# A change to a kernel

A Trainium2 kernel in raw Bass. Each change is traced through the code before it is run; then its result is given, and at the end why.

## The inputs

From the reference program:

~~~python
D_MODEL = 1024
BATCH = 1
SEQ = 1024
DEPTH = 2
CHUNK = 64
N_EVEN = (DEPTH + 1) // 2
N_ODD = DEPTH // 2
RMS_EPS = 1e-6
L2_EPS = 1e-6
F32 = jnp.float32
BRANCH_WIDTH = D_MODEL // 2
MIX_WIDTH = 2 * BRANCH_WIDTH
GDN_HEAD_DIM = 128
GDN_HEADS = BRANCH_WIDTH // GDN_HEAD_DIM
GDN_CONV = 4
SWA_HEAD_DIM = 64
SWA_Q_HEADS = BRANCH_WIDTH // SWA_HEAD_DIM
SWA_KV_HEADS = SWA_Q_HEADS // 4
SWA_KV_WIDTH = SWA_KV_HEADS * SWA_HEAD_DIM
SWA_WINDOW = 128
SWA_WINDOW_CHUNKS = SWA_WINDOW // CHUNK
REL_BUCKETS = 32
REL_MAX_DIST = SWA_WINDOW
S5_GROUP = 16
S5_GROUPS = BRANCH_WIDTH // S5_GROUP
S5_STATE = 64
RWKV_HEAD_DIM = 64
RWKV_HEADS = BRANCH_WIDTH // RWKV_HEAD_DIM
RWKV_DECAY_LORA = 64
RWKV_A_LORA = 64
RWKV_GN_EPS = 64e-5
RWKV_SHIFT_WIDTH = 3 * BRANCH_WIDTH + RWKV_DECAY_LORA + RWKV_A_LORA
EVEN_SIZES = (3 * BRANCH_WIDTH, GDN_HEADS, GDN_HEADS, BRANCH_WIDTH, BRANCH_WIDTH, SWA_KV_WIDTH, SWA_KV_WIDTH, BRANCH_WIDTH)
EVEN_COLS = sum(EVEN_SIZES)
~~~

The reference program's inputs, by name, type and shape:

~~~text
x: float32 [1, 1024, 1024]
even_norm: float32 [1, 1024]
even_w_in: float32 [1, 1024, 3336]
gdn_conv_w: float32 [1, 4, 1536]
gdn_a_log: float32 [1, 4]
gdn_dt_bias: float32 [1, 4]
gdn_out_norm: float32 [1, 128]
swa_q_norm: float32 [1, 64]
swa_k_norm: float32 [1, 64]
swa_sinks: float32 [1, 8]
even_w_out: float32 [1, 1024, 1024]
rel_bias: float32 [32, 8]
odd_norm: float32 [1, 1024]
odd_w_in: float32 [1, 1024, 3200]
s5_lambda_re: float32 [1, 32, 64]
s5_lambda_im: float32 [1, 32, 64]
s5_log_step: float32 [1, 32]
s5_b_re: float32 [1, 32, 64, 16]
s5_b_im: float32 [1, 32, 64, 16]
s5_c_re: float32 [1, 32, 16, 64]
s5_c_im: float32 [1, 32, 16, 64]
s5_d: float32 [1, 512]
s5_w_glu: float32 [1, 512, 1024]
rwkv_mu: float32 [1, 1664]
rwkv_w0: float32 [1, 512]
rwkv_w2: float32 [1, 64, 512]
rwkv_a0: float32 [1, 512]
rwkv_a2: float32 [1, 64, 512]
rwkv_k_k: float32 [1, 512]
rwkv_k_a: float32 [1, 512]
rwkv_r_k: float32 [1, 8, 64]
rwkv_ln_w: float32 [1, 512]
rwkv_ln_b: float32 [1, 512]
odd_w_out: float32 [1, 1024, 1024]
~~~

## The kernel

This version passes the check below. Parts that the changes do not touch are left out, as marked.

~~~python
from contextlib import ExitStack
import math
import numpy as np
import concourse.bass as bass
from concourse import mybir
F32 = mybir.dt.float32
F32R = mybir.dt.float32r
I32 = mybir.dt.int32
ALU = mybir.AluOpType
ACT = mybir.ActivationFunctionType
AX = mybir.AxisListType.X
D, T, P = 1024, 1024, 128
KT = D // P
NT = T // P
W = D // 2
# ... lines 16 to 21 stand in the diff
ODD = dict(u=0, zc=W, r=2 * W, k=3 * W, v=4 * W, wa=5 * W, zd=5 * W + P)
ODD_COLS = 6 * W + P
# ... lines 24 to 27 left out
C_START = C_HOT + 192
C_SUM = C_START + 1024
C_SUM2 = C_SUM + 63
C_PARAM = C_SUM2 + 63
C_ROW = C_PARAM + 6
C_QUARTER = C_ROW + 32
# ... lines 34 to 57 left out
    for at, n, scale, eps in ((0, 8, 1, 64 * RMS_EPS), (8, 2, 1 / 64, RMS_EPS), (10, 4, 128, 128 * L2_EPS), (14, 4, 1, L2_EPS)):
# ... lines 59 to 77 left out
        self.ps = ctx.enter_context(nc.psum_tensor("banks", [P, 8, 512], F32))
    def sem(self, name, kept=False):
        handle = self.nc.alloc_semaphore(name=name)
        if not kept:
            self.taken.append(handle)
        return handle
    def done_sems(self, first, last):
        old, self.taken = self.taken[:first] + self.taken[last:], self.taken[first:last]
        return old
    def old_sems(self):
        old, self.taken = self.taken, []
        return old
    def clear(self, pool, old):
        for handle in old:
            pool.sem_clear(handle)
    def release(self, old):
        for handle in old:
            self.nc.release_semaphore(handle)
    def rounded(self, name, col, shape):
        t = self.nc.alloc_sbuf_tensor_at(name, [P, int(np.prod(shape))], F32R, offset=self.base + 4 * col)
        v = t[:, :]
        if len(shape) == 2:
            v = v.rearrange("p (a b) -> p a b", b=shape[1])
        return v
    def at(self, col, shape, rows=(0, P)):
        n = int(np.prod(shape))
        (lo, area), = [(lo, area) for lo, hi, area in self.areas if lo <= col and col + n <= hi]
        v = area[rows[0]:rows[1], col - lo:col - lo + n]
        if len(shape) == 1:
            return v
        names = "abcd"[:len(shape)]
        return v.rearrange(f"p ({' '.join(names)}) -> p {' '.join(names)}", **{x: s for x, s in zip(names[1:], shape[1:])})
A_CST = 0
A_TABLE = 2400
A_EARLY = 2592
A_MISC = 3200
A_BIG = 4224
A_F = [20608 + 4096 * i for i in range(7)]
A_T = 49280
GDN_INVERT = dict(blocks=A_F[3], lanes=A_F[3] + 1024, scratch=A_F[3] + 2048, corner=A_T + 3100)
# ... lines 118 to 121 left out
        self.eng, self.sem, self.n = eng, sem, 0
# ... lines 123 to 126 left out
def bc(ap, n):
    p, a = ap.shape
    return ap.rearrange("p (a o) -> p a o", o=1).to_broadcast([p, a, n])
# ... lines 130 to 133 left out
def norm_transpose(co, tag, src, gain, ahead, first=None, kept=None, stored=()):
# ... lines 135 to 147 left out
    gained, summed, squared, rooted, inverted, scaled, turned, gained_x, high, low_even, low_odd, one_hot = (
        co.sem(f"{tag}_{x}") for x in ("gain", "summed", "squared", "rooted", "inverted", "scaled", "turned", "gained_x", "high",
                                       "low_even", "low_odd", "one_hot"))
# ... lines 151 to 234 left out
        def _(pool):
            for n in range(0, 2 * NT, 2):
                pool.wait_ge(high, n + 1)
                nc.gpsimd.tensor_tensor(part(xl, n), tmp[n % 4], part(xh, n).bitcast(F32), ALU.subtract).then_inc(low_even, 1)
        @block.tensor
        def _(pe):
            for i in range(NT):
                pe.wait_ge(scaled, i + 1)
                for h in range(2):
                    n = 2 * i + h
                    if n >= 8:
                        pe.wait_ge(gained_x, n - 7)
                    for k in range(4):
                        last = nc.tensor.matmul(co.ps[:, n % 8, k * P:(k + 1) * P], ring[i % deep][:, (4 * h + k) * P:(4 * h + k + 1) * P],
                                                diagonal[i % 4], start=True, stop=True)
                    last.then_inc(turned, 1)
def weight_slot(co, n):
    return co.at(A_F[5] + 1024 * (n % 3), (KT, P))
def project_ahead(co, tag, w, blocks, small=None):
    co.weights_in = [co.sem(f"{tag}_w{i}") for i in range(3)]
    co.small_in = co.sem(f"{tag}_small_in")
    loads = [(weight_slot(co, n), w[:, blocks[n][0]:blocks[n][0] + P].rearrange("(k p) n -> p k n", p=P), co.weights_in[n]) for n in range(3)]
# ... lines 257 to 266 left out
def together(*programs):
    def of(name):
        mine = [program[name] for program in programs if name in program]
        def steps_of(eng):
            steps = [program(eng) for program in mine]
            due = [next(step, NEVER) for step in steps]
            while min(due, default=NEVER) < NEVER:
                i = due.index(min(due))
                yield due[i]
                due[i] = next(steps[i], NEVER)
        return steps_of
    return {name: of(name) for name in ("sync", "tensor", "gpsimd", "scalar", "vector")}
def side_by_side(co, *programs):
    of = lambda name: [program[name] for program in programs if name in program]
    with co.nc.Block() as block:
        @block.sync
        def _(sp):
            in_turn(sp, *of("sync"))
        @block.tensor
        def _(pe):
            in_turn(pe, *of("tensor"))
        @block.gpsimd
        def _(pool):
            in_turn(pool, *of("gpsimd"))
        @block.scalar
        def _(act):
            in_turn(act, *of("scalar"))
        @block.vector
        def _(dve):
            in_turn(dve, *of("vector"))
    for program in programs:
# ... lines 298 to 305 left out
def project(co, tag, w, blocks, conv_w=None, small=None, mu=None, also=None, beside=None, glu=None):
# ... lines 307 to 322 left out
    cw_in, high, low, multiplied, evacuated, convolved, tanhed, finished, pads, dch = (
        co.sem(f"{tag}_{x}") for x in ("cw_in", "high", "low", "multiplied", "evacuated", "convolved", "tanhed", "finished", "pads", "dch"))
# ... lines 325 to 334 left out
    for n, (_, kind, _) in enumerate(blocks):
# ... lines 336 to 346 left out
    banks = lambda b: co.ps[:, b:b + 2, :]
    co.u_spilled, co.finished, co.small_out = spilled, finished, small_out
    co.convolved = convolved
    tmp_of = lambda n: tmp[0 if n in glu_no else post_no.get(n, 0) % 2]
    with nc.Block() as block:
# ... lines 352 to 511 left out
        def _(dve):
# ... lines 513 to 522 left out
            for n, (col, kind, dst) in enumerate(blocks):
# ... lines 524 to 537 left out
                if n in post_no:
# ... lines 539 to 541 left out
                    if kind == "glu":
# ... lines 543 to 547 left out
                        nc.vector.scalar_tensor_tensor(y.rearrange("p (c j) -> p j c", j=SC8), a_, 0.25, t_.rearrange("p (j c) -> p j c", j=SC8),
                                                       ALU.mult, ALU.mult).then_inc(finished, 1)
                    else:
# ... lines 551 to 643 stand in the diff
    rows = slice(32 * b, 32 * b + 32)
    return nc.scalar.activation(dst[rows, first:first + 4, :], store[rows, first:first + 4, 32 * b:32 * b + 32], ACT.Copy)
def invert(co, tag, store, at, first_bank=0, four=False, pace=lambda t: t, paces={}, ready=None, free=None):
# ... lines 647 to 655 left out
    bank = lambda rows, i, s: co.ps[rows, i, :].rearrange("p (m s) -> p m s", s=s)
    pair = [(first_bank + 2 * h * four, first_bank + 2 * h * four + 1) for h in range(2)]
    of_group = lambda g: first_bank + g % (4 if four else 2)
    cleared, chain, x_ready, v_ready, zeroed, x_placed, v_placed, y_made, y_out, z_made, x10_out, z_out, yy_made, yy_out, zz_made, zz_out = (
        co.sem(f"{tag}_{x}") for x in ("cleared", "chain", "x_ready", "v_ready", "zeroed", "x_placed", "v_placed", "y_made", "y_out", "z_made",
                                       "x10_out", "z_out", "yy_made", "yy_out", "zz_made", "zz_out"))
# ... lines 662 to 807 left out
    def finished(eng):
        eng.wait_ge(zz_made, 4)
        eng.wait_ge(zz_out, 4)
    return dict(gpsimd=gpsimd, vector=vector, scalar=scalar, tensor=tensor, finished=finished, made=((zz_made, 4), (zz_out, 4)))
def gdn_invert(co):
    program = invert(co, "gi", co.at(A_F[4], (NT * HG, P)), GDN_INVERT, first_bank=4, four=True, paces=dict(
        gpsimd=lambda t: 16 if t < 30 else 21, vector=lambda t: 14 + t / 10.8 if t < 40 else 21 if t < 50 else 23,
        tensor=lambda t: 19.5 if t < 40 else 20.5 if t < 46 else 21.5 if t < 53 else 22.5, scalar=lambda t: 18 if t < 37 else 20 if t < 42 else 21 if t < 46 else 22), ready=(co.n_sliced, 16), free=(co.n_made, NT))
    finished = program.pop("finished")
    own = program["scalar"]
    def scalar(act):
        yield from own(act)
        yield 23.5
        finished(act)
    program["scalar"] = scalar
    return program
def by_head_of(co, out, rows):
    nc = co.nc
    own = slice(0, 2 * NT * HG)
    return nc.vector.tensor_tensor(out[own, :, :], rows[own, :].bitcast(F32).rearrange("p (o t) -> p o t", o=1).to_broadcast([2 * NT * HG, HG, P]),
                                   bc(co.at(A_CST + C_HEAD, (HG,), (0, 2 * NT * HG)), P), ALU.mult)
# ... lines 829 to 831 left out
def gdn_front(co, a_log, dt_bias):
    nc = co.nc
    k = co.at(A_F[1], (HG, T))
    N, Q, ROW = NT * HG, T // 4, 14
# ... lines 836 to 847 left out
    sq = [co.at(A_F[3] + 1024 * i, (T,)) for i in range(3)]
    rows = co.at(A_F[3] + 3072, (Q,))
    high, low = (co.rounded(f"k_rows_{n}", A_F[3] + 1024 * i, (T,)) for i, n in enumerate(("hi", "lo")))
    scale, eps = (co.at(A_CST + C_PARAM + i, (1,)) for i in range(2))
    own_quarter = co.at(A_CST + C_QUARTER, (4,))
    quarters = [(slice(32 * q, 32 * q + 32), slice(Q * q, Q * q + Q)) for q in range(4)]
# ... lines 854 to 858 left out
    bank = lambda b: co.ps[:, b, :].rearrange("p (h t) -> p h t", h=HG)
    loaded, on_act, on_dve, on_pe, squared, summed, rooted, inverted, high_r, low_r, spread, normed, cumulated, products, decayed, n_made, clipped, sliced, rowed, headed, dch = (
        co.sem(f"gdf_{x}") for x in ("loaded", "on_act", "on_dve", "on_pe", "squared", "summed", "rooted", "inverted", "high_r", "low_r", "spread", "normed",
                                     "cumulated", "products", "decayed", "n_made", "clipped", "sliced", "rowed", "headed", "dch"))
    co.n_sliced, co.n_made = sliced, n_made
    def sync(sp):
        yield 0
        sp.dma_start(dtb, dt_bias.rearrange("(o h) -> o h", o=1).to_broadcast([P, HG])).then_inc(loaded, 16)
        sp.dma_start(alog, a_log.rearrange("(o h) -> o h", o=1).to_broadcast([P, HG])).then_inc(loaded, 16)
# ... lines 868 to 889 left out
        nc.scalar.activation(part, part, ACT.Exp, scale=-1.0).then_inc(on_act, 1)
# ... lines 891 to 899 left out
        for q, (_, of) in enumerate(quarters):
# ... lines 901 to 964 left out
    def vector(dve):
# ... lines 966 to 991 left out
        for q, (_, of) in enumerate(quarters):
# ... lines 993 to 996 left out
        for n in range(HG):
            yield 8 + n // 2
            dve.wait_ge(spread, n + 1)
            v = k[:, n, :].rearrange("p (h t) -> p h t", h=2)
            nc.vector.tensor_tensor(v, v, co.ps[:, 4 + 2 * (n % 2):6 + 2 * (n % 2), :], ALU.mult).then_inc(normed, 1)
# ... lines 1002 to 1004 left out
        for c in range(NT):
            yield 10 + c // 2
            dve.wait_ge(decayed, c + 1)
            dve.wait_ge(products, c + 1)
# ... lines 1009 to 1015 stand in the diff
    rows_in = slice(0, 2 * NT * HG)
    n_st = co.at(A_F[4], (NT * HG, P))
    G = A_BIG + 2112
    qk_at, kt_at, bv_at = ([co.at(G + 1536 * i + 512 * j, (HG, P)) for i in range(2)] for j in range(3))
    decay, grow = ([co.at(G + 3072 + 1024 * j + 512 * i, (HG, P)) for i in range(2)] for j in range(2))
    VN, R, S = co.at(G + 5120, (HG, P)), co.at(A_BIG + 15552, (HG, P)), co.at(A_T + 3072, (HG, P))
    ident, upper = co.at(A_CST + C_ID, (P,)), co.at(A_CST + C_UT0, (P,))
    incl = upper.rearrange("p (o t) -> p o t", o=1).to_broadcast([P, HG, P])
    bank = lambda b: co.ps[:, b, :].rearrange("p (h t) -> p h t", h=HG)
# ... lines 1025 to 1030 left out
    pairs = lambda c: [(2 * c + pair, pair, (2 * pair, 2 * pair + 1)) for pair in range(2)]
# ... lines 1032 to 1043 left out
    def tensor(pe):
        for c in range(-1, NT):
            ct, nt = slice(c * P, (c + 1) * P), slice((c + 1) * P, (c + 2) * P)
            if c >= 0:
# ... lines 1048 to 1058 left out
                for n, pair, heads in pairs(c):
                    pe.wait_ge(resid, 2 * (n + 1))
                    for j, h in enumerate(heads):
                        last = nc.tensor.matmul(second_half(pair)[:, j, :], n_st[:, c * HG + h, :], R[:, h, :], start=True, stop=True)
                    last.then_inc(vn_made, 1)
            if c + 1 < NT:
# ... lines 1065 to 1070 stand in the diff
                for h in range(HG):
                    last = nc.tensor.transpose(bank(3)[:, h, :], k[:, h, nt], ident)
# ... lines 1073 to 1154 left out
    return dict(gpsimd=gpsimd, tensor=tensor, vector=vector, scalar=scalar)
def bias_beside(co, rel_bias, early):
# ... lines 1157 to 1160 left out
    co.skew = nc.dram_tensor("bias_by_query", (heads, 64 * 192), F32, kind="Internal").ap()
# ... lines 1162 to 1165 left out
        loads = early(sp)
# ... lines 1167 to 1178 left out
    def tensor(pe):
        yield 3
        pe.wait_ge(tabled, 16)
        nc.tensor.matmul(co.ps[0:heads, 7, 0:192], rb, co.at(A_CST + C_HOT, (192,), (0, 32)), start=True, stop=True).then_inc(hotted, 1)
    def vector(dve):
        yield 4
        dve.wait_ge(hotted, 1)
        nc.vector.tensor_copy(table, co.ps[0:heads, 7, 0:192]).then_inc(tabulated, 1)
    return dict(sync=sync, tensor=tensor, vector=vector)
def swa_views(co):
    kd = co.at(A_BIG + 8256, (2, T + 64))
    vw = co.at(A_BIG + 8256 + 2176, (16, P))
# ... lines 1191 to 1197 stand in the diff
    qb = co.at(A_F[3], (WB, T))
    sink, no_sink = co.at(A_MISC + 564, (WB,)), co.at(A_MISC + 696, (WB,))
    ident = co.at(A_CST + C_ID, (P,))
# ... lines 1201 to 1205 left out
    moved, padded, vw_turned, vout, doubled, biased, biases = (co.sem(f"swp_{x}") for x in ("moved", "padded", "turned", "vout", "doubled", "biased", "biases"))
    sunk = co.sem("swp_sunk")
    scored, added, maxed, inverted, powered, normed, turned, pt_out, mixed, gated, dch = (
        co.sem(f"swa_{x}") for x in ("scored", "added", "maxed", "inverted", "powered", "normed", "turned", "pt_out", "mixed", "gated", "dch"))
    banks = co.ps[:, 4:4 + C, :].rearrange("p c (h t) -> p (c h) t", h=WB)
    of_chunks = lambda x: x.rearrange("p (c h) -> p c h", c=C)
    per_chunk = lambda x: x.rearrange("p (o h) -> p o h", o=1).to_broadcast([P, C, WB])
# ... lines 1213 to 1222 stand in the diff
        for to, src, sem in ahead:
            sp.dma_start(to, src).then_inc(sem, 16)
    def gpsimd(pool):
        yield -10
# ... lines 1227 to 1244 stand in the diff
                    pe.wait_ge(pt_out, C * (n - 1) + c + 1)
                    for g in range(2):
                        for h in range(2):
                            at = 64 * (WB * c + 2 * g)
                            last = nc.tensor.matmul(co.ps[64 * h:64 * h + 64, 6 + (n - 1) % 2, at:at + P].rearrange("p (b t) -> p b t", b=2),
                                                    vw[:, C * (n - 1) + c, 64 * g:64 * g + 64], pt[(n - 1) % 2][:, WB * c + 2 * g:WB * c + 2 * g + 2, 64 * h:64 * h + 64],
# ... lines 1251 to 1257 stand in the diff
                    pe.wait_ge(padded, 2)
                    pe.wait_ge(doubled, 2)
# ... lines 1260 to 1263 left out
                for c in range(C):
                    for b in range(WB):
                        m = C * (n + 1) + c
                        for h in range(2):
                            own = slice(64 * h, 64 * h + 64)
                            last = nc.tensor.matmul(banks[own, WB * c + b, :], qb[own, b, 64 * m:64 * m + 64],
# ... lines 1270 to 1276 stand in the diff
                    for m in range(WB * c, WB * c + WB):
                        last = nc.tensor.transpose(banks[:, m, :], sc[n % 3][:, m, :], ident)
# ... lines 1279 to 1289 stand in the diff
        nc.vector.tensor_copy(bias0[:, :, 64:P], bias[:, :, 64:P]).then_inc(biases, 1)
# ... lines 1291 to 1307 stand in the diff
                    dve.wait_ge(turned, C * (n - 1))
                if n < 0:
                    nc.vector.tensor_tensor(sc[i][:, 0:WB, :], banks[:, 0:WB, :], bias0, ALU.add).then_inc(dch, 1)
                    link.n += 1
                    nc.vector.tensor_tensor(sc[i][:, WB:2 * WB, :], banks[:, WB:2 * WB, :], bias, ALU.add).then_inc(added, 1)
                    dve.wait_ge(dch, link.n)
                else:
                    nc.vector.tensor_tensor(sc[i].rearrange("p (c h) t -> p c (h t)", c=C), co.ps[:, 4:4 + C, :],
                                            bias.rearrange("p (o h) t -> p o (h t)", o=1).to_broadcast([P, C, WB * P]), ALU.add).then_inc(added, 1)
# ... lines 1317 to 1319 left out
                nc.vector.tensor_tensor(of_chunks(es[i]), per_chunk(sink), of_chunks(nm[i]), ALU.add).then_inc(maxed, 1)
    def scalar(act):
# ... lines 1322 to 1340 stand in the diff
                    act.wait_ge(turned, C * n + c + 1)
                    nc.scalar.activation(pt[n % 2][:, WB * c:WB * c + WB, :], banks[:, WB * c:WB * c + WB, :], ACT.Copy).then_inc(pt_out, 1)
    return dict(sync=sync, gpsimd=gpsimd, tensor=tensor, vector=vector, scalar=scalar)
NORM_PACES = dict(scalar=(0, 0.5, 4, 7), tensor=(3, 8, 10, 11), vector=(1, 2, 5, 7))
FINISH_PACES = dict(scalar=(0, 0, 1, 5, 8, 13), tensor=(0, 4, 7, 11, 13, 17), vector=(0, 0, 5.2, 7, 9, 15.5))
def delta_norm(co, x, gain, gate):
    nc = co.nc
    Q, N = T // 4, WB
    here = A_F[4]
# ... lines 1350 to 1368 stand in the diff
            nc.scalar.activation(high[:, of], rows, ACT.Copy, scale=own_quarter[:, q:q + 1]).then_inc(high_r, 1)
    def tensor(pe):
        yield 4
        for n in range(N):
            pe.wait_ge(squared, n + 1)
            for own, of in quarters:
                last = nc.tensor.matmul(co.ps[own, 6, 0:Q], co.at(A_CST + C_SUM + 31 - n, (32,)), sq[n][:, of], start=n == 0, stop=n == N - 1)
            last.then_inc(summed, 1)
        for n in range(N):
            yield 10.95 + 0.1 * n
            pe.wait_ge(low_r, 4)
            for h in range(2):
                if n >= 1:
                    pe.wait_ge(normed, 2 * n - 1 + h)
                hs = slice(512 * h, 512 * h + 512)
                spreader = co.hot_r[:, n:n + 1].to_broadcast([P, P])
                nc.tensor.matmul(co.ps[:, 6 + h, :], spreader, low[:, hs], start=True, stop=False)
                nc.tensor.matmul(co.ps[:, 6 + h, :], spreader, high[:, hs], start=False, stop=True).then_inc(spread, 1)
    def vector(dve):
        yield 3
# ... lines 1389 to 1394 stand in the diff
        yield 11
        dve.wait_ge(inverted, 1)
        for q, (_, of) in enumerate(quarters):
            dve.wait_ge(high_r, q + 1)
            nc.vector.scalar_tensor_tensor(low[:, of], rows, own_quarter[:, q:q + 1], high[:, of].bitcast(F32), ALU.mult, ALU.subtract).then_inc(low_r, 1)
        for n in range(2, N):
            dve.wait_ge(squared, n + 1)
            nc.vector.tensor_tensor(x[n], x[n], gate[n], ALU.mult).then_inc(gated, 1)
        yield 12
        for n in range(N):
            dve.wait_ge(gated, n + 1)
            for h in range(2):
                hs = slice(512 * h, 512 * h + 512)
                dve.wait_ge(spread, 2 * n + h + 1)
                nc.vector.scalar_tensor_tensor(x[n][:, hs], x[n][:, hs], gain, co.ps[:, 6 + h, :], ALU.mult, ALU.mult).then_inc(normed, 1)
    return dict(scalar=scalar, tensor=tensor, vector=vector), normed
def project_out(co, tag, w, mixed, hi_at, lo_at, res, dst, stored, paces, ready, freed, w_at, rows, early, fetched=False, fetch={}, keep=None, split=(), slots=range(KT)):
# ... lines 1412 to 1429 left out
    summed, squared, rooted, rated = (co.sem(f"{tag}_{x}") for x in ("summed", "squared", "rooted", "rated"))
# ... lines 1431 to 1500 left out
    def vector(dve):
# ... lines 1502 to 1508 left out
        for t in range(NT):
# ... lines 1510 to 1512 left out
            if keep and t < NT - 1:
# ... lines 1514 to 1516 left out
                nc.vector.reciprocal(rs[:, t:t + 1], sd[:, t:t + 1]).then_inc(rated, 1)
    return dict(sync=sync, scalar=scalar, tensor=tensor, vector=vector)
def start(co):
    nc = co.nc
    co.constants_in, co.identity_in, set_ = co.sem("constants"), co.sem("identity"), co.sem("epsilons")
    co.xt = [co.rounded(f"xt_{n}", A_BIG + 8192 * i, (KT, T)) for i, n in enumerate(("hi", "lo"))]
    co.w_parts = [[co.rounded(f"w_{n}{i}", A_F[5] + 3072 + 2048 * m + 1024 * i, (KT, P)) for i in range(2)] for m, n in enumerate(("hi", "lo"))]
    co.small_parts = co.rounded("wsmall_parts", A_EARLY, (KT, 16))
    co.chunk_r = co.rounded("one_chunk", A_MISC + 992, (NT,))
    co.gc_rows = co.rounded("gc_rows", A_MISC + 864, (P,))
    co.gc_by_head = co.rounded("gc_by_head", A_BIG + 7744, (HG, P))
    co.row_parts = [co.rounded(f"rows_{n}", A_T + 1024 * i, (T,)) for i, n in enumerate(("hi", "lo"))]
# ... lines 1529 to 1536 stand in the diff
            for eps, col in co.eps_at.items():
                nc.gpsimd.memset(co.at(col, (1,)), eps).then_inc(set_, 1)
def even_layer(co, a, cst, x, dst):
    nc = co.nc
    q, k, v, qb = ([co.at(A_F[i] + T * b, (T,)) for b in range(WB)] for i in range(4))
    za, zb = ([co.at(A_F[i] + T * b, (T,)) for b in range(WB)] for i in (5, 6))
    kb, vb = co.at(A_BIG + 1088, (T,)), co.at(A_BIG + 64, (T,))
# ... lines 1544 to 1546 left out
    zg = nc.dram_tensor("even_gates", (2 * WB, P, T), F32, kind="Internal").ap()
    blocks += [(EVEN["za"] + P * b, "gate", zg[b]) for b in range(WB)]
    blocks += [(EVEN["zb"] + P * b, "gate", zg[WB + b]) for b in range(WB)]
    kvb = nc.dram_tensor("even_keys", (2, P, T), F32, kind="Internal").ap()
# ... lines 1551 to 1553 left out
    qn, kn, on = (co.at(A_MISC + 560 + i, (1,)) for i in range(3))
    col = lambda ap: ap.rearrange("(p o) -> p o", o=1)
    gains_in = co.sem("gains_in")
    gains = [(qn[0:64], col(a["swa_q_norm"][0]), gains_in), (qn[64:128], col(a["swa_q_norm"][0]), gains_in),
             (kn[0:64], col(a["swa_k_norm"][0]), gains_in), (kn[64:128], col(a["swa_k_norm"][0]), gains_in),
# ... lines 1559 to 1570 stand in the diff
    normed, delta_normed = delta_norm(co, v, on, za)
    side_by_side(co, cleared, normed,
# ... lines 1573 to 1575 left out
    return dict(kept=kept, stored=[(out_stored[i], 16 * len(range(i, NT, 3))) for i in range(3)])
SG, SP, SCH, SC8 = 32, 64, 16, 8
NPAIR = SG // 2
# ... lines 1579 to 1602 left out
        self.before = [[whole[:, 0:2, :], whole[:, 2:4, :]], half]
# ... lines 1604 to 1620 left out
def s5_early(co, a):
    s = co.s5 = S5(co)
    co.s5_loaded, co.b_in, co.d_in = (co.sem(f"s5_{x}", kept=True) for x in ("loaded", "b_in", "d_in"))
    def sync(sp):
        yield 4
        sp.dma_start(s.lam_re, a["s5_lambda_re"][0].rearrange("(a g) p -> g p a", g=2)).then_inc(co.s5_loaded, 16)
        yield 6
        sp.dma_start(s.lam_im, a["s5_lambda_im"][0].rearrange("(a g) p -> g p a", g=2)).then_inc(co.s5_loaded, 16)
        for i, name in enumerate(("re", "im")):
            yield 14 + 2 * i
            sp.dma_start(s.braw[i], a[f"s5_b_{name}"][0].rearrange("(a g) p c -> (g p) a c", g=2)).then_inc(co.b_in, 16)
        yield 18
        for g in range(2):
            sp.dma_start(s.log_step[64 * g:64 * g + 64, :], a["s5_log_step"][0].rearrange("(o a g) -> g o a", o=1, g=2)[g].to_broadcast([64, NPAIR])).then_inc(co.s5_loaded, 16)
        sp.dma_start(s.dcol, a["s5_d"][0].rearrange("(b p) -> p b", p=P)).then_inc(co.d_in, 16)
    return sync
def s5_ahead(co, a):
    co.c_in = co.sem("s5_c_in")
# ... lines 1639 to 1647 left out
    co.r7_loads = 16 * len(ahead)
    (step_out, rates, grown, angles, turned_angles, c_turned, c_taken, bp_made, ck_made, bp_turned, bp_taken, zeroed, k_made, k_out, placed,
     fed, scanned, made, y_out, cubed, tanhed, gelu, high, low, dch, ahead_in) = (co.sem(f"s5_{x}") for x in (
         "step_out", "rates", "grown", "angles", "turned_angles", "c_turned", "c_taken", "bp_made", "ck_made", "bp_turned", "bp_taken",
         "zeroed", "k_made", "k_out", "placed", "fed", "scanned", "made", "y_out", "cubed", "tanhed", "gelu", "high", "low", "dch", "ahead_in"))
# ... lines 1653 to 2012 left out
def clearing(co, at=-2, done=None):
    old = co.old_sems() if done is None else co.done_sems(*done)
    def gpsimd(pool):
        yield at
        co.clear(pool, old)
    return dict(gpsimd=gpsimd, old=old)
# ... lines 2019 to 2260 left out
def r7_state(co, x, base, sems, ready=()):
# ... lines 2262 to 2266 left out
    R, SA = (co.at(A_T + 1536 + 256 * i, (2, P)) for i in range(2))
    S = co.at(A_T + 2048 + 256 * half, (2, P))
    zeroed, turned, tok_out, pairs_made, kept, rs, r_out, solved, sa_out, ys, y_out, grown, added, updated = sems.values()
    N = NT * half
    G = (NT - 1) * half
# ... lines 2272 to 2424 left out
    def sync(sp):
        yield base
        sp.wait_ge(*free)
        for half in range(2):
            x = R7(co, half)
            for j in range(2):
                sp.dma_start(x.zd[:, j, :], gates[WB + x.b0 + j]).then_inc(gates_in, 16)
        sp.wait_ge(gates_in, 16 * 4)
# ... lines 2433 to 2475 left out
    def scalar(act):
        if half:
            yield pace(4)
            act.wait_ge(centred, 1)
            nc.scalar.activation(sq, y, ACT.Square).then_inc(squared, 1)
        yield pace(7)
        act.wait_ge(summed, 1)
        nc.scalar.activation(rs, var, ACT.Sqrt, bias=co.at(co.eps_at[GN_EPS], (1,)), scale=1.0 / 64).then_inc(rooted, 1)
        for j in range(2):
            yield pace(12.4 + (2 if half else 4) * j)
            act.wait_ge(turned, j + 1)
            nc.scalar.activation(yt[j], co.ps[:, first_bank:first_bank + 2, :].rearrange("p h t -> p (h t)"), ACT.Identity, bias=c_("ln_b", j), scale=c_("ln_w", j)).then_inc(mapped, 1)
    def tensor(pe):
        for j in range(2):
            yield pace(10 + 2.5 * j if half else 10 + 5 * j)
            pe.wait_ge(normed, 1)
            if j:
                pe.wait_ge(mapped, 1)
            for c in range(NT):
                last = nc.tensor.transpose(co.ps[:, first_bank + c // 4, (c % 4) * P:(c % 4 + 1) * P], x.kk[:, j, c * P:(c + 1) * P], ident)
            last.then_inc(turned, 1)
    return dict(vector=vector, scalar=scalar, tensor=tensor)
def split_ahead(co, w, rows, mixed, mh, ml, wr, loads, loaded, base):
# ... lines 2499 to 2502 left out
    N = len(mixed)
    def sync(sp):
        yield base + 1
        for k, sem in enumerate(loaded):
            sp.dma_start(wr[k], w[rows[k]:rows[k] + P, :]).then_inc(sem, 16)
        for dst, src in loads:
            sp.dma_start(dst, src).then_inc(fetched, 16)
        sp.wait_ge(fetched, 16 * len(loads))
    def scalar(act):
        for k in range(N):
            yield base + 72.5 + 3 * k
            act.wait_ge(done, k + 1)
            nc.scalar.activation(mh[k], mixed[k], ACT.Copy).then_inc(high_m, 1)
            yield base + 74.5 + 3 * k
            act.wait_ge(loaded[k], 16)
            nc.scalar.activation(wh[:, k, :], wr[k], ACT.Copy).then_inc(high_w, 1)
    def vector(dve):
        for k in range(N):
            yield base + 73.2 + 3 * k
            dve.wait_ge(high_m, k + 1)
            nc.vector.tensor_tensor(ml[k], mixed[k], mh[k].bitcast(F32), ALU.subtract).then_inc(low_m, 1)
            yield base + 75 + 3 * k
            dve.wait_ge(high_w, k + 1)
            nc.vector.tensor_tensor(wl[:, k, :], wr[k], wh[:, k, :].bitcast(F32), ALU.subtract).then_inc(low_w, 1)
# ... lines 2527 to 2595 left out
~~~

## The check

Each version is built for the chip and then run in the instruction-level simulator with its race detector on. The run must end, and the outputs must be finite and agree with the reference within bounds. A version can fail by a data race, a semaphore race, a deadlock, NaN or inf, wrong values, a read of memory that it has not written, or a refusal by the build. The simulator fills memory that was never written with NaN and refuses most reads of bytes that still belong to an earlier tile.

## Change 1, to the kernel above

~~~diff
--- before.py
+++ after.py
@@ -16,6 +16,7 @@
 WB = W // P
 HG = 4
 RMS_EPS, L2_EPS, GN_EPS = 1e-6, 1e-6, 64e-5
+HEAD = W // HG
 EVEN = dict(q=0, k=W, v=2 * W, beta=3 * W, za=3 * W + 2 * HG, qb=4 * W + 2 * HG, kb=5 * W + 2 * HG,
             vb=5 * W + 2 * HG + P, zb=5 * W + 2 * HG + 2 * P)
 EVEN_COLS = 6 * W + 2 * HG + 2 * P
@@ -551,93 +552,87 @@
                         nc.vector.scalar_tensor_tensor(y, t_, 1.0, y, ALU.add, ALU.mult).then_inc(finished, 1)
                 aside.upto(n)
             aside.upto(NB)
-def norm_blocks(co, tag, items, params, fetch=(), ahead=(), late=None, expand=None):
+def swa_norms(co, queries, key, gains, loads, later):
     nc = co.nc
-    old = co.old_sems() if late is not None else []
     R, Q = 32, T // 4
+    items = [(x, gains[0]) for x in queries] + [(key, gains[1])]
+    N = len(items)
     sq = [co.at(A_T + 1024 * i, (T,)) for i in range(3)]
     rows = co.at(A_T + 2048, (Q,))
     high, low = co.row_parts
-    scale, eps = (co.at(A_CST + C_PARAM + 2 * params + i, (1,)) for i in range(2))
-    first_row = np.cumsum([0] + [P // item[1] for item in items]).tolist()
-    hot, pairs = co.hot_r, co.pairs_r
+    scale, eps = (co.at(A_CST + C_PARAM + i, (1,)) for i in range(2))
+    pairs = co.pairs_r
     own_quarter = co.at(A_CST + C_QUARTER, (4,))
     quarters = [(slice(R * q, R * q + R), slice(Q * q, Q * q + Q)) for q in range(4)]
-    N = len(items)
-    paired, squared, summed, rooted, inverted, high_r, low_r, spread, normed, gated, fetched = (co.sem(f"{tag}_{x}") for x in (
-        "paired", "squared", "summed", "rooted", "inverted", "high_r", "low_r", "spread", "normed", "gated", "fetched"))
-    late_in, expanded = co.sem(f"{tag}_late"), co.sem(f"{tag}_expanded")
+    paired, squared, summed, rooted, inverted, high_r, low_r, spread, normed, key_in, value_in, gates_in, other_in, expanded = (co.sem(f"eq_{x}") for x in (
+        "paired", "squared", "summed", "rooted", "inverted", "high_r", "low_r", "spread", "normed", "key_in", "value_in", "gates_in", "other_in", "expanded"))
     hs = [slice(512 * h, 512 * h + 512) for h in range(2)]
-    gates = [n for n, item in enumerate(items) if item[3] is not None]
-    with nc.Block() as block:
-        if fetch or ahead:
-            @block.sync
-            def _(sp):
-                for dst, src, sem in ahead:
-                    sp.dma_start(dst, src).then_inc(sem, 16)
-                if late is not None:
-                    sp.dma_start(*late).then_inc(late_in, 16)
-                for dst, src in fetch:
-                    sp.dma_start(dst, src).then_inc(fetched, 16)
-                if fetch:
-                    sp.wait_ge(fetched, 16 * len(fetch))
-        @block.scalar
-        def _(act):
-            for n, item in enumerate(items):
-                if n >= 3:
-                    act.wait_ge(summed, n - 2)
-                if late is not None and item[0] is late[0]:
-                    act.wait_ge(late_in, 16)
-                nc.scalar.activation(sq[n % 3], item[0], ACT.Square).then_inc(squared, 1)
-            act.wait_ge(summed, N)
-            nc.scalar.activation(rows, co.ps[:, 0, 0:Q], ACT.Sqrt, bias=eps, scale=scale).then_inc(rooted, 1)
-            act.wait_ge(inverted, 1)
-            for q, (_, of) in enumerate(quarters):
-                nc.scalar.activation(high[:, of], rows, ACT.Copy, scale=own_quarter[:, q:q + 1]).then_inc(high_r, 1)
-        @block.gpsimd
-        def _(pool):
-            for n in gates:
-                pool.wait_ge(squared, n + 1)
-                nc.gpsimd.tensor_tensor(items[n][0], items[n][0], items[n][3], ALU.mult).then_inc(gated, 1)
-            co.clear(pool, old)
-        @block.tensor
-        def _(pe):
-            for n, item in enumerate(items):
-                pe.wait_ge(squared, n + 1)
-                at = (C_SUM if item[1] == 128 else C_SUM2) + R - 1 - first_row[n]
-                for own, of in quarters:
-                    last = nc.tensor.matmul(co.ps[own, 0, 0:Q], co.at(A_CST + at, (R,)), sq[n % 3][:, of], start=n == 0, stop=n == N - 1)
-                last.then_inc(summed, 1)
-            pe.wait_ge(paired, 1)
-            pe.wait_ge(low_r, 4)
-            for n, item in enumerate(items):
-                if n >= 3:
-                    pe.wait_ge(normed, n - 2)
-                r = first_row[n]
-                for h in range(2):
-                    out = co.ps[:, 2 + 2 * (n % 3) + h, :]
-                    spreader = pairs[:, r // 2, :] if item[1] == 64 else hot[:, r:r + 1].to_broadcast([P, P])
-                    nc.tensor.matmul(out, spreader, low[:, hs[h]], start=True, stop=False)
-                    last = nc.tensor.matmul(out, spreader, high[:, hs[h]], start=False, stop=True)
-                last.then_inc(spread, 1)
-        @block.vector
-        def _(dve):
-            nc.vector.tensor_copy(pairs.rearrange("p i (m c) -> p (i m) c", c=64), bc(co.at(A_CST + C_ROW, (10,)), 64)).then_inc(paired, 1)
-            if expand is not None:
-                by_head_of(co, *expand).then_inc(expanded, 1)
-            dve.wait_ge(rooted, 1)
-            nc.vector.reciprocal(rows, rows).then_inc(inverted, 1)
-            dve.wait_ge(inverted, 1)
-            for q, (_, of) in enumerate(quarters):
-                dve.wait_ge(high_r, q + 1)
-                nc.vector.scalar_tensor_tensor(low[:, of], rows, own_quarter[:, q:q + 1], high[:, of].bitcast(F32), ALU.mult, ALU.subtract).then_inc(low_r, 1)
-            for n, (x, group, gain, gate) in enumerate(items):
-                dve.wait_ge(spread, n + 1)
-                if gate is not None:
-                    dve.wait_ge(gated, gates.index(n) + 1)
-                v = x.rearrange("p (h t) -> p h t", h=2)
-                nc.vector.scalar_tensor_tensor(v, v, gain, co.ps[:, 2 + 2 * (n % 3):4 + 2 * (n % 3), :], ALU.mult, ALU.mult).then_inc(normed, 1)
-    co.release(old)
+    order = [N - 1] + list(range(N - 1))
+    def sync(sp):
+        yield -30
+        sp.dma_start(*loads[0]).then_inc(key_in, 16)
+        sp.dma_start(*loads[1]).then_inc(value_in, 16)
+        for load in loads[2:]:
+            sp.dma_start(*load).then_inc(gates_in, 16)
+        for load in later:
+            sp.dma_start(*load).then_inc(other_in, 16)
+        yield 200
+        sp.wait_ge(gates_in, 16 * len(loads[2:]))
+        sp.wait_ge(other_in, 16 * len(later))
+    def scalar(act):
+        yield -30
+        for n, (x, _) in enumerate(items):
+            if n >= 3:
+                act.wait_ge(summed, n - 2)
+            if x is key:
+                act.wait_ge(key_in, 16)
+            nc.scalar.activation(sq[n % 3], x, ACT.Square).then_inc(squared, 1)
+        yield -4.5
+        act.wait_ge(summed, N)
+        nc.scalar.activation(rows, co.ps[:, 4, 0:Q], ACT.Sqrt, bias=eps, scale=scale).then_inc(rooted, 1)
+        yield -2.5
+        act.wait_ge(inverted, 1)
+        for q, (_, of) in enumerate(quarters):
+            nc.scalar.activation(high[:, of], rows, ACT.Copy, scale=own_quarter[:, q:q + 1]).then_inc(high_r, 1)
+    def tensor(pe):
+        yield -30
+        for n in range(N):
+            pe.wait_ge(squared, n + 1)
+            for own, of in quarters:
+                last = nc.tensor.matmul(co.ps[own, 4, 0:Q], co.at(A_CST + C_SUM2 + R - 1 - 2 * n, (R,)), sq[n % 3][:, of], start=n == 0, stop=n == N - 1)
+            last.then_inc(summed, 1)
+        for i, n in enumerate(order):
+            yield 0.5 + 1.2 * i
+            if i == 0:
+                pe.wait_ge(paired, 1)
+                pe.wait_ge(low_r, 4)
+            if i >= 2:
+                pe.wait_ge(normed, i - 1)
+            for h in range(2):
+                out = co.ps[:, 4 + 2 * (i % 2) + h, :]
+                nc.tensor.matmul(out, pairs[:, n, :], low[:, hs[h]], start=True, stop=False)
+                last = nc.tensor.matmul(out, pairs[:, n, :], high[:, hs[h]], start=False, stop=True)
+            last.then_inc(spread, 1)
+    def vector(dve):
+        yield -30
+        by_head_of(co, co.gc_by_head, co.gc_rows).then_inc(expanded, 1)
+        nc.vector.tensor_copy(pairs.rearrange("p i (m c) -> p (i m) c", c=64), bc(co.at(A_CST + C_ROW, (10,)), 64)).then_inc(paired, 1)
+        yield -3.5
+        dve.wait_ge(rooted, 1)
+        nc.vector.reciprocal(rows, rows).then_inc(inverted, 1)
+        yield -2
+        dve.wait_ge(inverted, 1)
+        for q, (_, of) in enumerate(quarters):
+            dve.wait_ge(high_r, q + 1)
+            nc.vector.scalar_tensor_tensor(low[:, of], rows, own_quarter[:, q:q + 1], high[:, of].bitcast(F32), ALU.mult, ALU.subtract).then_inc(low_r, 1)
+        for i, n in enumerate(order):
+            yield 1 + 1.2 * i
+            x, gain = items[n]
+            dve.wait_ge(spread, i + 1)
+            v = x.rearrange("p (h t) -> p h t", h=2)
+            nc.vector.scalar_tensor_tensor(v, v, gain, co.ps[:, 4 + 2 * (i % 2):6 + 2 * (i % 2), :], ALU.mult, ALU.mult).then_inc(normed, 1)
+    return dict(sync=sync, scalar=scalar, tensor=tensor, vector=vector, key_normed=(normed, 1), all_normed=(normed, N), value_in=(value_in, 16), gates_in=(gates_in, 16 * len(loads[2:])),
+                expanded=(expanded, 1))
 def strided(ap, at, *dims):
     return bass.AP(ap.tensor, ap.offset + at, [list(ap.ap[0])] + [list(d) for d in dims])
 def diagonal_blocks(nc, dst, store, first, b):
@@ -1009,7 +1004,35 @@
             link(nc.vector.tensor_tensor(scored[c % 2], bank(6 + c % 2), decay[c % 2], ALU.mult))
             nc.vector.tensor_tensor(n_st[:, c * HG:(c + 1) * HG, :], scored[c % 2], strict, ALU.mult).then_inc(n_made, 1)
     return dict(sync=sync, scalar=scalar, tensor=tensor, vector=vector)
-def gdn_state(co):
+def q_sums(co):
+    nc = co.nc
+    q, Q, N = co.at(A_F[0], (HG, T)), T // 4, 2 * HG
+    sq = co.at(A_T + 3356, (T // 2,))
+    squared, summed, kept = (co.sem(f"gdq_{x}") for x in ("squared", "summed", "kept"))
+    def scalar(act):
+        for n in range(N):
+            h, t = n // 2, n % 2
+            yield 15 + 0.5 * n
+            act.wait_ge(co.finished, HG + h + 1)
+            if n:
+                act.wait_ge(summed, n)
+            nc.scalar.activation(sq, q[:, h, 512 * t:512 * t + 512], ACT.Square).then_inc(squared, 1)
+    def tensor(pe):
+        for n in range(N):
+            h, t = n // 2, n % 2
+            yield 15.5 + 0.5 * n
+            pe.wait_ge(squared, n + 1)
+            for i in range(2):
+                own = slice(32 * (2 * t + i), 32 * (2 * t + i) + 32)
+                last = nc.tensor.matmul(co.ps[own, 7, 0:Q], co.at(A_CST + C_SUM + 31 - h, (32,)), sq[:, Q * i:Q * i + Q], start=h == 0, stop=h == HG - 1)
+            last.then_inc(summed, 1)
+    def vector(dve):
+        yield 20.2
+        dve.wait_ge(summed, N)
+        nc.vector.tensor_copy(co.q_squares, co.ps[:, 7, 0:Q]).then_inc(kept, 1)
+    co.q_kept = kept
+    return dict(scalar=scalar, tensor=tensor, vector=vector)
+def gdn_state(co, expanded):
     nc = co.nc
     q, k, v = (co.at(A_F[i], (HG, T)) for i in range(3))
     beta, _, gc, _, ktl, egl, nbe = (co.at(at, (NT * HG,)) for at in gdn_views())
@@ -1065,6 +1088,8 @@
                 yield 10 * c + 4
                 if c >= 0:
                     pe.wait_ge(v_out, c + 1)
+                if c < 0:
+                    pe.wait_ge(*expanded)
                 nc.tensor.matmul(bank(2), co.chunk_r[rows_in, c + 1:c + 2].to_broadcast([2 * NT * HG, P]), co.gc_by_head[rows_in, :, :], start=True, stop=True).then_inc(cumulated, 1)
                 if c >= 0:
                     pe.wait_ge(qkd, c + 1)
@@ -1191,7 +1216,7 @@
     bias = co.at(A_BIG + 8256 + 2176 + 2048, (WB, P))
     bias0 = co.at(A_BIG + 8256 + 2176 + 2048 + 512, (WB, P))
     return kd, vw, bias, bias0
-def swa_attend(co, sinks, zb, ahead):
+def swa_attend(co, sinks, zb, ahead, norms, late):
     nc = co.nc
     kd, vw, bias, bias0 = swa_views(co)
     kb, vbp = co.at(A_BIG + 1088, (T,)), co.at(A_BIG, (T + 64,))
@@ -1213,10 +1238,11 @@
     def sync(sp):
         yield -9
         for h in range(2):
-            sp.dma_start(kd[64 * h:64 * h + 64, 1 - h, 64:], kb[64 - 64 * h:128 - 64 * h, :]).then_inc(moved, 16)
-        for h in range(2):
             slid = co.skew.rearrange("(b h) z -> h b z", h=2)[h][:, 63:63 + 64 * 191].rearrange("b (q x) -> q b x", x=191)
             sp.dma_start(bias[64 * h:64 * h + 64, :, :], slid[:, :, 0:P]).then_inc(biased, 16)
+        sp.wait_ge(*norms["key_normed"])
+        for h in range(2):
+            sp.dma_start(kd[64 * h:64 * h + 64, 1 - h, 64:], kb[64 - 64 * h:128 - 64 * h, :]).then_inc(moved, 16)
         sp.wait_ge(moved, 32)
         sp.wait_ge(biased, 32)
         sp.wait_ge(scored, steps)
@@ -1227,18 +1253,20 @@
         nc.gpsimd.memset(vbp[:, 0:64], 0.0).then_inc(padded, 1)
         nc.gpsimd.memset(kd[:, :, 0:64], 0.0).then_inc(padded, 1)
         for n in range(steps):
-            yield 10 * n + 2
+            yield late + 10 * n + 2
             pool.wait_ge(inverted, n + 1)
             nc.gpsimd.tensor_tensor(sc[n % 3], sc[n % 3], bc(sm[n % 3], P), ALU.mult).then_inc(normed, 1)
     def tensor(pe):
-        yield -9
+        yield late - 9
         pe.wait_ge(padded, 1)
+        pe.wait_ge(*norms["value_in"])
+        pe.wait_ge(*norms["all_normed"])
         for n in range(NC):
             last = nc.tensor.transpose(co.ps[:, 4 + n // 4, (n % 4) * P:(n % 4 + 1) * P], vbp[:, 64 * n:64 * n + P], ident)
         last.then_inc(vw_turned, 1)
         for n in range(-1, steps + 1):
             if n >= 1:
-                yield 10 * n + 1
+                yield late + 10 * n + 1
                 if n >= 3:
                     pe.wait_ge(gated, n - 2)
                 for c in range(C):
@@ -1251,7 +1279,7 @@
                                                     start=True, stop=True)
                 last.then_inc(mixed, 1)
             if n + 1 < steps:
-                yield 10 * n + (2 if n >= 0 else 8)
+                yield late + 10 * n + (2 if n >= 0 else 8)
                 if n < 0:
                     pe.wait_ge(vout, 1)
                     pe.wait_ge(moved, 32)
@@ -1270,7 +1298,7 @@
                                                     kd[own, b // 2, 64 * m:64 * m + P], start=True, stop=True)
                 last.then_inc(scored, 1)
             if 0 <= n < steps:
-                yield 10 * n + 6
+                yield late + 10 * n + 6
                 pe.wait_ge(normed, n + 1)
                 pe.wait_ge(added, min(n + 2, steps))
                 for c in range(C):
@@ -1279,11 +1307,12 @@
                     last.then_inc(turned, 1)
     def vector(dve):
         link = Chain(dve, dch)
-        yield -9
+        yield late - 9
+        dve.wait_ge(*norms["key_normed"])
         for h in range(2):
             nc.vector.tensor_copy(kd[64 * h:64 * h + 64, h, 64:], kb[64 * h:64 * h + 64, :]).then_inc(doubled, 1)
         nc.vector.memset(bias0[:, :, 0:64], NEG).then_inc(biases, 1)
-        yield -2.5
+        yield late - 2.5
         dve.wait_ge(sunk, 32)
         nc.vector.tensor_scalar(no_sink, sink, -1.0, None, ALU.mult).then_inc(biases, 1)
         dve.wait_ge(biased, 32)
@@ -1291,17 +1320,19 @@
         dve.wait_ge(biases, 3)
         for n in range(-1, steps + 1):
             if n >= 1:
-                yield 10 * n + 1
+                yield late + 10 * n + 1
                 dve.wait_ge(mixed, n)
+                if n == 1:
+                    dve.wait_ge(*norms["gates_in"])
                 z = zb[:, :, C * 64 * (n - 1):C * 64 * n].rearrange("p b (c t) -> p b c t", c=C)
                 nc.vector.tensor_tensor(z, z, co.ps[:, 6 + (n - 1) % 2, :].rearrange("p (c b t) -> p b c t", b=WB, c=C), ALU.mult).then_inc(gated, 1)
             if 0 <= n < steps:
-                yield 10 * n + 2
+                yield late + 10 * n + 2
                 dve.wait_ge(powered, C * WB * (n + 1) + n + 1)
                 link(nc.vector.tensor_tensor(sm[n % 3], sm[n % 3], es[n % 3], ALU.add))
                 nc.vector.reciprocal(sm[n % 3], sm[n % 3]).then_inc(inverted, 1)
             if n + 1 < steps:
-                yield 10 * n + (3 if n >= 0 else 8)
+                yield late + 10 * n + (3 if n >= 0 else 8)
                 i = (n + 1) % 3
                 dve.wait_ge(scored, n + 2)
                 if n >= 2:
@@ -1322,19 +1353,19 @@
         yield -10
         for h in range(2):
             act.dma_start(sink[64 * h:64 * h + 64, :], sinks.rearrange("(o b h) -> h o b", o=1, h=2)[h].to_broadcast([64, WB])).then_inc(sunk, 16)
-        yield -7
+        yield late - 7
         act.wait_ge(vw_turned, 1)
         nc.scalar.activation(vw.rearrange("p (b n) d -> p b (n d)", b=4), co.ps[:, 4:8, :], ACT.Copy).then_inc(vout, 1)
         for n in range(-1, steps):
             if n + 1 < steps:
-                yield 10 * n + (6 if n >= 0 else 8)
+                yield late + 10 * n + (6 if n >= 0 else 8)
                 i = (n + 1) % 3
                 act.wait_ge(maxed, n + 2)
                 nc.scalar.activation(es[i], es[i], ACT.Exp).then_inc(powered, 1)
                 for m in range(C * WB):
                     nc.scalar.activation(sc[i][:, m, :], sc[i][:, m, :], ACT.Exp, bias=nm[i][:, m:m + 1], accum_out=sm[i][:, m:m + 1]).then_inc(powered, 1)
             if n >= 0:
-                yield 10 * n + 7
+                yield late + 10 * n + 7
                 if n >= 2:
                     act.wait_ge(mixed, n - 1)
                 for c in range(C):
@@ -1350,19 +1381,18 @@
     sq = [co.at(here + 1024 * i, (T,)) for i in range(N)]
     high, low = (co.rounded(f"eo_rows_{n}", here + 2048 + 1024 * i, (T,)) for i, n in enumerate(("hi", "lo")))
     rows = co.at(here, (Q,))
-    scale, eps = (co.at(A_CST + C_PARAM + 2 + i, (1,)) for i in range(2))
     own_quarter = co.at(A_CST + C_QUARTER, (4,))
     quarters = [(slice(32 * q, 32 * q + 32), slice(Q * q, Q * q + Q)) for q in range(4)]
-    squared, summed, rooted, inverted, high_r, low_r, spread, gated = (
-        co.sem(f"eo_{n}") for n in ("squared", "summed", "rooted", "inverted", "high_r", "low_r", "spread", "gated"))
+    squared, summed, joined, rooted, inverted, high_r, low_r, spread, gated = (
+        co.sem(f"eo_{n}") for n in ("squared", "summed", "joined", "rooted", "inverted", "high_r", "low_r", "spread", "gated"))
     normed = co.sem("eo_normed")
     def scalar(act):
         yield 1
         for n in range(N):
             nc.scalar.activation(sq[n], x[n], ACT.Square).then_inc(squared, 1)
         yield 8
-        act.wait_ge(summed, N)
-        nc.scalar.activation(rows, co.ps[:, 6, 0:Q], ACT.Sqrt, bias=eps, scale=scale).then_inc(rooted, 1)
+        act.wait_ge(joined, 1)
+        nc.scalar.activation(rows, rows, ACT.Sqrt, bias=co.at(co.eps_at[HEAD * RMS_EPS * L2_EPS], (1,)), scale=1.0 / HEAD).then_inc(rooted, 1)
         yield 11
         act.wait_ge(inverted, 1)
         for q, (_, of) in enumerate(quarters):
@@ -1389,6 +1419,9 @@
         for n in range(2):
             dve.wait_ge(squared, n + 1)
             nc.vector.tensor_tensor(x[n], x[n], gate[n], ALU.mult).then_inc(gated, 1)
+        yield 7.5
+        dve.wait_ge(summed, N)
+        nc.vector.scalar_tensor_tensor(rows, co.q_squares, HEAD * HEAD * RMS_EPS, co.ps[:, 6, 0:Q], ALU.mult, ALU.add).then_inc(joined, 1)
         yield 9
         dve.wait_ge(rooted, 1)
         nc.vector.reciprocal(rows, rows).then_inc(inverted, 1)
@@ -1529,8 +1562,9 @@
     co.row_parts_big = [co.rounded(f"rows_big_{n}", A_BIG + 1024 * i, (T,)) for i, n in enumerate(("hi", "lo"))]
     co.two_pairs_r = co.rounded("two_pairs", A_T + 3632, (2, P))
     co.hot_r = co.rounded("one_hot", A_MISC + 832, (32,))
-    co.pairs_r = co.rounded("pairs", A_T + 3072, (5, P))
-    co.eps_at = {RMS_EPS: A_MISC + 568, GN_EPS: A_MISC + 569, 128 * L2_EPS: A_MISC + 570, 64 * RMS_EPS: A_MISC + 571}
+    co.pairs_r = co.rounded("pairs", A_BIG + 13504, (5, P))
+    co.q_squares = co.at(A_T + 3600, (T // 4,))
+    co.eps_at = {RMS_EPS: A_MISC + 568, GN_EPS: A_MISC + 569, 128 * L2_EPS: A_MISC + 570, 64 * RMS_EPS: A_MISC + 571, HEAD * RMS_EPS * L2_EPS: A_MISC + 572}
     with nc.Block() as block:
         @block.gpsimd
         def _(pool):
@@ -1559,12 +1593,12 @@
              (on, col(a["gdn_out_norm"][0]), gains_in)]
     norm_transpose(co, "en", x, a["even_norm"][0], project_ahead(co, "ep", a["even_w_in"][0], blocks, small) + gains, first=cst)
     project(co, "ep", a["even_w_in"][0], blocks, conv_w=a["gdn_conv_w"][0], small=small, also=(gains_in, 16 * len(gains)),
-            beside=together(bias_beside(co, a["rel_bias"], s5_early(co, a)), gdn_front(co, a["gdn_a_log"][0], a["gdn_dt_bias"][0]), gdn_invert(co)))
-    norm_blocks(co, "eq", [(x_, 64, qn, None) for x_ in qb] + [(kb, 64, kn, None)] + [(x_, 128, 1.0, None) for x_ in q], 0, late=(kb, kvb[0]), expand=(co.gc_by_head, co.gc_rows),
-                fetch=[(vb, kvb[1])] + [(zb[b], zg[WB + b]) for b in range(WB)] + [(za[b], zg[b]) for b in range(WB)])
+            beside=together(bias_beside(co, a["rel_bias"], s5_early(co, a)), gdn_front(co, a["gdn_a_log"][0], a["gdn_dt_bias"][0]), q_sums(co), gdn_invert(co)))
     w_in = [co.sem(f"eout_w{k}", kept=True) for k in range(3)]
     w_ahead = [(co.at(A_F[3] + 1024 * k, (D,)), a["even_w_out"][0][W + k * P:W + (k + 1) * P, :], sem) for k, sem in enumerate(w_in)]
-    side_by_side(co, swa_attend(co, a["swa_sinks"][0], co.at(A_F[6], (WB, T)), w_ahead), gdn_state(co))
+    cleared = clearing(co, at=-20)
+    norms = swa_norms(co, qb, kb, (qn, kn), [(kb, kvb[0]), (vb, kvb[1])] + [(zb[b], zg[WB + b]) for b in range(WB)], [(za[b], zg[b]) for b in range(WB)])
+    side_by_side(co, cleared, norms, swa_attend(co, a["swa_sinks"][0], co.at(A_F[6], (WB, T)), w_ahead, norms, 15), gdn_state(co, norms["expanded"]))
     kept = [co.at(A_F[4 if t < 4 else 3] + 1024 * (t % 4), (D,)) for t in range(NT)]
     out_stored = [co.sem(f"eout_stored{i}", kept=True) for i in range(3)]
     cleared = clearing(co, at=100)
~~~

### Trace

1. Hunks in order.
 - `HEAD = W // HG` = 128.
 - `norm_blocks` becomes `swa_norms`: N = 5 items (four `qb`, `kb`); sums in PSUM bank 4, spreads in banks 4-7; squares at A_T..A_T+3072.
 - New `q_sums`: SBUF A_T+3356 (512 columns), PSUM bank 7, semaphores `gdq_*`, result in `co.q_squares`, handle `co.q_kept`.
 - `gdn_state` takes `expanded`.
 - `swa_attend` takes `norms` and `late` = 15.
 - `delta_norm` joins its own sums with `q_squares`.
 - `start`: `pairs_r` moves to A_BIG+13504, `q_squares` sits at A_T+3600, one more epsilon at A_MISC+572.
 - `even_layer`: `q_sums` goes beside the projection, before `gdn_invert`; the norms run beside attention and state.

2. Is dropping q's own norm right algebraically? The state output is linear in q. The true factor is s² = 1/(128(|q|²+L2)). Scaling the RMS denominator gives Σo²/128 + 128·RMS·|q|² + 128·RMS·L2. The code forms `co.q_squares, HEAD * HEAD * RMS_EPS, co.ps[:, 6, 0:Q]`, then Sqrt with scale 1/128 and bias HEAD·RMS·L2. (Σo² + 128²·RMS·|q|²)/128 gives the same terms. The row layout agrees: for t = 0, i = 1, h = 2, `own` is 32..63 and the column is C_SUM+31-2, so row 34, as in `delta_norm` for quarter 1, n = 2. Rows 4-31 of a quarter hold zero, and sqrt(1.28e-10) is positive, so the reciprocal stays finite. The join has one PSUM input, as a VectorE instruction may.

3. Do the SBUF places collide? `pairs_r` is A_BIG+13504..14144. `bias0` ends at 12480+512+512 = 13504, and gdn's `R` begins at 15552. gdn's `S` is A_T+3072..3584, clear of `q_squares` 3600..3856. `sq` of `q_sums`, 3356..3868, does overlap `q_squares`, but the copy waits `summed, N`, after the last matmul has read `sq`. The places of `sc` and `pt` are in omitted lines. The epsilon constant is written by the loop over `co.eps_at`.

4. Does `swa_norms` beside the attention deadlock or race? Scalar: squares 0-2 go freely, 3 waits `summed` 1, 4 waits `key_in` and `summed` 2; Sqrt waits 5. Tensor: i = 0 handles n = 4 in banks 4,5 after `low_r` 4, which follows the Sqrt that read bank 4; i = 2 waits `normed` 1, i = 4 waits `normed` 3. Vector: reciprocal at -3.5, residues at -2, norms at 1 to 5.8. `rows` lies on `sq[2]`, but the Sqrt waits all five sums. The attention's PE work at 6 waits `all_normed` 5, fed by vector steps at or before 5.8. On sync, bias loads come before the `key_normed` wait. gdn's `expanded` wait at -6 is fed from -30. No cycle appears.

5. Are the new consumers of loaded data guarded? `kd` copies on DVE wait `key_normed`; the DMA halves wait it on sync. The value transposes wait `padded` 1 and `value_in` 16. `zb` is first multiplied at n = 1 behind `gates_in`. `za` is used only in a later Block, and sync waits `other_in` at 200. `clearing(co, at=-20)` takes semaphores made before the norms' own, and `w_in` is kept. These close.

6. Now `q_sums` and bank 7. On PE, `nc.tensor.matmul(co.ps[own, 7, 0:Q], ...)` runs at pace 15.5 + 0.5n: n = 0 at 15.5, n = 3 at 17.0, n = 7 at 19.0. On DVE the only reader is `nc.vector.tensor_copy(co.q_squares, co.ps[:, 7, 0:Q]).then_inc(kept, 1)`, at 20.2 after `summed` 8. Accumulation itself is sound: for each t, h = 0 has start in its own quadrant, and later h add there; quadrants differ for the four `own` slices. The single `sq` is reused only after `summed, n`.

7. Who else owns bank 7 in this Block? `bias_beside` at 3-4, `gdn_front` through `bank(6 + c % 2)`, and `gdn_invert` with `first_bank=4, four=True`: `pair` = [(4,5),(6,7)], `of_group` = 4 + g % 4, so banks 4-7. Its PE paces are 19.5 for t < 40, 20.5 for t < 46, 21.5, 22.5. So the inversion's products are issued on PE right after the last q sum at 19.0.

8. What holds the inversion off bank 7 until the DVE copy has finished? One printed guard of the inversion is `free=(co.n_made, NT)`, that is, gdn_front's DVE reads, c = 7 at pace 13. That count reaches 8 well before 20.2. The copy's own signal is `kept`, stored as `co.q_kept = kept`; no printed line waits on it, and the inversion's lines are unchanged code written before that name existed. `gdn_invert` was not altered to take it.

9. Could another dependency order it indirectly? On DVE the inversion's steps t < 40 stand at 14 + t/10.8, at most 17.7, before the copy; the next are at 21. A PE product at 19.5 fed by those earlier DVE steps, or by scalar steps at 18, can start without the copy. Only products that need DVE results from pace 21 on are ordered behind it, by a wait on that DVE work. The project's own PE waits at or below block 19 cannot depend on DVE at 20.2 either. Which products at 19.5 and 20.5 use bank 7 is in omitted lines, but the bank tuples cover 6 and 7 for the second half, and a first stage skipping them would be odd.

10. What would the overlap be? A TensorE write and a VectorE read of one bank and quadrant with no semaphore between. The Trainium skill's PSUM page says the hardware does not arbitrate: such a pair must be semaphore-guarded by bank × quadrant. Should PE run first, `q_squares` would also hold inversion data, but it only enters multiplied by 0.0164, and the unordered pair is met before that.

11. The start of `q_sums` has a similar question: its first bank 7 write waits `squared`, whose own printed wait is `finished` ≥ 5, not `n_made` 8. DVE's last read of bank 7 stands at 13 and PE's write at 15.5, so the projection's evacuation waits, in omitted lines, may order it. That place stays open.

12. Weighing: the arithmetic, addresses and paces of the norms close. The unordered reuse of bank 7, `q_sums`' DVE copy against the inversion's matmuls, has a semaphore created for it and no waiter. The forecast is a data race on PSUM bank 7 during the even projection; the remaining doubt is the omitted bank use inside `invert`.

Verdict before the run: it fails with a data race (chance of passing: 20 in 100).

### Result

The version failed with a data race.

~~~text
PsumBankConflict: PSUM bank conflict (core 0): PE WRITE(banks) and the earlier DVE READ(banks) both use PSUM bank 7, partitions 96-127, and nothing orders them: the earlier instruction is DVE instruction #209 and engine PE is only synchronized with DVE instructions through #202.
Prior Instruction I-3020 : DVE TensorCopy wait:S[gdq_summed]>=8 out=[dt.float32@temporaries_52_set+3600:[[3888, 128], [1, 256]]] in=[dt.float32@banks_set+3584:[[4096, 128], [1, 256]]]  update:S[gdq_kept]++1
Current Instruction I-1733 :  PE Matmult out=[dt.float32@banks_set+396800:[[4096, 32], [1, 32]]] in=[dt.float32@features_51_set+1848832:[[28672, 32], [1, 32]], dt.float32@features_51_set+1853536:[[28672, 32], [1, 32]]] start_tensor_calc=True stop_tensor_calc=True tile_size=(32, 32) tile_position=(64, 96) 
~~~

## Trying a fix

Steps 7 and 8 found this fault. The earlier instruction is DVE #209, the `gdq_kept` TensorCopy; PE is synchronized only through #202. PE's 32 by 32 product at offset 396800 = 96 * 4096 + 3584 lands in bank 7, partition 96. The repair needs a PE wait on `co.q_kept`, and a copy early enough to feed it.

~~~diff
--- before.py
+++ after.py
@@ -810,4 +810,10 @@
         tensor=lambda t: 19.5 if t < 40 else 20.5 if t < 46 else 21.5 if t < 53 else 22.5, scalar=lambda t: 18 if t < 37 else 20 if t < 42 else 21 if t < 46 else 22), ready=(co.n_sliced, 16), free=(co.n_made, NT))
     finished = program.pop("finished")
+    own_tensor = program["tensor"]
+    def tensor(pe):
+        yield 19.5
+        pe.wait_ge(co.q_kept, 1)
+        yield from own_tensor(pe)
+    program["tensor"] = tensor
     own = program["scalar"]
     def scalar(act):
@@ -1013,5 +1019,5 @@
         for n in range(N):
             h, t = n // 2, n % 2
-            yield 15 + 0.5 * n
+            yield 15.25 + 0.25 * n
             act.wait_ge(co.finished, HG + h + 1)
             if n:
@@ -1021,5 +1027,5 @@
         for n in range(N):
             h, t = n // 2, n % 2
-            yield 15.5 + 0.5 * n
+            yield 15.5 + 0.25 * n
             pe.wait_ge(squared, n + 1)
             for i in range(2):
@@ -1028,5 +1034,5 @@
             last.then_inc(summed, 1)
     def vector(dve):
-        yield 20.2
+        yield 18.2
         dve.wait_ge(summed, N)
         nc.vector.tensor_copy(co.q_squares, co.ps[:, 7, 0:Q]).then_inc(kept, 1)
~~~

Every inversion product now follows the copy. A wait at 19.5 on a copy left at 20.2 could deadlock through the projection's blocks, so the sums end at 17.25 and the copy stands at 18.2. The first PE sum keeps pace 15.5, so its order after gdn_front's reads should hold. Remaining risks are the left-out pacing rules and, hidden until now, the left-out `sc` and `pt` places and the reordered norms in the next Block. Chance of passing: 72 in 100.

The patched version passed the check.

The run confirms that the wait and the new paces together pass the simulator; the patched version was not run on a chip. It cures the fault: the wait on `co.q_kept` orders every inversion product behind the copy. It gives up any overlap of the copy with inversion products in banks 4 to 6. The deadlock feared at 20.2 is a guess at left-out pacing rules, and the wait without the new paces was not run.

## Why change 1 failed

The deciding rule is PSUM bank ownership. The PSUM page of the Trainium skill gives it for a TensorE write against a VectorE access of one bank and quadrant: a semaphore must order the two.

Before the change, the inversion's printed `free=(co.n_made, NT)` covers `gdn_front`'s reads and no later reader.

A chip is exposed too: the skill says the hardware does not arbitrate, and an overlap raises `PSUM_COLLISION` and can return wrong data to the reader.

The trace in hindsight. Steps 7 and 8 decided it: banks 4 to 7 for the inversion, and `kept` with no printed waiter. Step 9 rested on left-out lines: which products use bank 7, and what the projection's PE waits bring. The message settles the missing order. It names no function, but its product is the inversion's: the row of 28672 columns is that of the seven `A_F` places, so at partition 64 the two operands stand at `A_F[3]` + 1536, in the `lanes` of `GDN_INVERT`, and at `A_F[4]` + 2144, in the store that `gdn_invert` passes. Step 11's doubt, the entry to bank 7 after `gdn_front`, stays in the patched version, where the first sum keeps pace 15.5 without a printed `n_made` wait. That version passed, so in the simulator some left-out line likely orders it; which line is not printed.

To carry over. When a new step borrows a PSUM bank beside a program that already uses it, check the handover out as well as in: where another engine uses the same bank and quadrant next, that use must be ordered after the last read, for instance by a wait on the read's semaphore or by a chain of waits that leads back to it, since pace numbers order only one queue.
